# A change to a kernel

A Trainium2 kernel in raw Bass. Each change is traced through the code before it is run; then its result is given, and at the end why.

## The inputs

From the reference program:

~~~python
D_MODEL = 2048
BATCH = 1
SEQ = 512
DEPTH = 1
MIX_W = D_MODEL
POOL_W = MIX_W // 4
POOL_WINDOWS = (2, 4, 8, 16)
POOL_GROUP = POOL_W // len(POOL_WINDOWS)
GLA_W = MIX_W // 4
GLA_HEADS = 4
GLA_DV = GLA_W // GLA_HEADS
GLA_DK = GLA_DV // 2
GLA_RANK = 16
GLA_GATE_NORM = 16.0
GLA_CHUNK = 64
NSA_W = MIX_W // 2
NSA_HEAD_DIM = 64
NSA_HEADS = NSA_W // NSA_HEAD_DIM
NSA_GROUPS = 4
NSA_KV_W = NSA_GROUPS * NSA_HEAD_DIM
CMP_BLOCK = 32
CMP_STRIDE = 16
CMP_HIDDEN = 256
SLC_BLOCK = 64
N_SELECT = 16
WINDOW = 512
NSA_QBLOCK = 32
FORCE_BONUS = 100.0
FFN_HIDDEN = -(-8 * D_MODEL // (3 * 256)) * 256
EPS = 1e-6
IN_SIZES = (
    POOL_W,
    GLA_HEADS * GLA_DK,
    GLA_HEADS * GLA_DK,
    GLA_W,
    GLA_W,
    GLA_RANK,
    NSA_W,
    NSA_KV_W, NSA_KV_W,
    NSA_KV_W, NSA_KV_W,
    NSA_KV_W, NSA_KV_W,
    NSA_HEADS * 3,
)
IN_W = sum(IN_SIZES)
kernel_name = 'hybrid_pool_gla_nsa_block'
_drawn_inputs = setup_inputs
def setup_inputs(seed: int = 0) -> dict:
    key = jax.random.key(seed)
    ks = jax.random.split(key, 20)
    f32 = jnp.float32
    nrm = lambda k, shape, scale: jax.random.normal(k, shape, f32) * scale
    L, D = DEPTH, D_MODEL
    return {
        'x': nrm(ks[0], (BATCH, SEQ, D), 1.0),
        'c': nrm(ks[1], (BATCH, D), 1.0),
        'norm_mix_gain': 1.0 + nrm(ks[2], (L, D), 0.05),
        'norm_ffn_gain': 1.0 + nrm(ks[3], (L, D), 0.05),
        'w_mod': nrm(ks[4], (L, D, 6 * D), 0.5 * D ** -0.5),
        'b_mod': nrm(ks[5], (L, 6 * D), 0.02),
        'w_in': nrm(ks[6], (L, D, IN_W), D ** -0.5),
        'w_out': nrm(ks[7], (L, MIX_W, D), MIX_W ** -0.5),
        'pool_w': nrm(ks[8], (L, len(POOL_WINDOWS), POOL_GROUP, POOL_GROUP), POOL_GROUP ** -0.5),
        'pool_scale': 1.0 + nrm(ks[9], (L, POOL_W), 0.1),
        'gla_w_gk_up': nrm(ks[10], (L, GLA_RANK, GLA_HEADS * GLA_DK), GLA_RANK ** -0.5),
        'gla_b_gk': nrm(ks[11], (L, GLA_HEADS * GLA_DK), 0.02),
        'gla_norm_gain': 1.0 + nrm(ks[12], (L, GLA_DV), 0.05),
        'nsa_q_gain': 1.0 + nrm(ks[13], (L, NSA_HEAD_DIM), 0.05),
        'nsa_k_gain': 1.0 + nrm(ks[14], (L, 3, NSA_HEAD_DIM), 0.05),
        'nsa_cmp_pos': nrm(ks[15], (L, 2, CMP_BLOCK, NSA_HEAD_DIM), 0.02),
        'nsa_cmp_w1': nrm(ks[16], (L, 2, CMP_BLOCK * NSA_HEAD_DIM, CMP_HIDDEN), (CMP_BLOCK * NSA_HEAD_DIM) ** -0.5),
        'nsa_cmp_w2': nrm(ks[17], (L, 2, CMP_HIDDEN, NSA_HEAD_DIM), CMP_HIDDEN ** -0.5),
        'w_ffn_in': nrm(ks[18], (L, D, 2 * FFN_HIDDEN), D ** -0.5),
        'w_ffn_out': nrm(ks[19], (L, FFN_HIDDEN, D), FFN_HIDDEN ** -0.5),
    }
def setup_inputs(seed=0):
    import zlib
    import numpy as np
    out = dict(_drawn_inputs(seed))
    spreads = {}
    factors = {'norm_mix_gain': 4.135,
     'norm_ffn_gain': 3.877,
     'pool_scale': 4.072,
     'gla_w_gk_up': 3.573,
     'gla_b_gk': 38.889,
     'gla_norm_gain': 8.0,
     'nsa_q_gain': 8.0,
     'nsa_k_gain': 8.0,
     'nsa_cmp_pos': 34.26}
    for name, (base, spread) in spreads.items():
        noise = np.random.default_rng([zlib.crc32(name.encode()), seed]).standard_normal(out[name].shape)
        drawn = base * np.exp(spread * noise) if base else spread * noise
        out[name] = jnp.asarray(drawn.astype(out[name].dtype))
    for name, factor in factors.items():
        out[name] = (out[name] * factor).astype(out[name].dtype)
    return out
~~~

## The kernel

This version passes the check below. Parts that the changes do not touch are left out, as marked.

~~~python
from contextlib import ExitStack
import numpy as np
import concourse.bass as bass
from concourse import mybir
P = 128
D = 2048
S = 512
T = S // P
KD = D // P
U = 512
FFN = -(-8 * D // (3 * 256)) * 256
FG = FFN // (4 * P)
H, G, DH = 16, 4, 64
R = H // G
NCMP = 32
# ... lines 16 to 20 left out
FAR = 1e30
# ... lines 22 to 29 left out
V_C, V_GMIX, V_GFFN, V_B, V_GKB, V_PSC, V_SLOPE, V_POS, V_END = 0, 16, 32, 48, 144, 146, 150, 166, 198
# ... lines 31 to 38 left out
        self.eng, self.sem, self.n, self.off = eng, sem, 0, 0
# ... lines 40 to 48 left out
def layer_kernel(nc, xt, wstream, mstream, vecs, rows, tabs, cmp_tab, up, pool_w, w1, w2, out):
    with ExitStack() as ctx:
        def sem(name):
            return ctx.enter_context(nc.semaphore(name))
        place = [16512]
        def at(name, shape, dt=F32, offset=None):
            size = int(np.prod(shape[1:])) * 4
            if offset is None:
                offset = place[0]
                place[0] += -(-size // 32) * 32
            assert offset + size <= 229344, name
            return nc.alloc_sbuf_tensor_at(name, shape, dt, offset=offset)
# ... lines 61 to 72 left out
        KB = 1024
        xs_base = pbase + 56 * KB
        qk_base = xs_base + 4 * 2 * G * 544
        lg_base = qk_base + 16 * KB
        tab_base = lg_base + 2 * KB
        gate_base = tab_base + 8 * KB
        poolT = at("poolT", [P, 4, S], F32, pbase)
        u_tok = at("u_tok", [P, T, U], F32, pbase)
        v_tok = at("v_tok", [P, T, U], F32, pbase + 8 * KB)
        g_tok = at("g_tok", [P, T, U], F32, pbase + 16 * KB)
        q_tok = at("q_tok", [P, G, T, R * DH], F32, pbase + 24 * KB)
        kv_tok = [at(f"kv_tok{b}", [P, T, U], F32, pbase + (40 + 8 * b) * KB) for b in range(2)]
        xs = at("xs", [P, 2, G, 544], F32, xs_base)
        qkT = at("qkT", [P, 4, S], F32, qk_base)
        att = at("att", [P, T * LH, P], F32, qk_base + 8 * KB)
        lgT = at("lgT", [P, S], F32, lg_base)
        ptab = at("ptab", [P, 12, P], F32, tab_base)
        poolw = at("poolw", [P, 4 * P], F32, tab_base + 6 * KB)
# ... lines 91 to 96 left out
        rq = at("rq", [P, 2, 2 * T * R])
# ... lines 98 to 106 left out
        modx = at("modx", [P, 4, 2 * U], F32, xs_base)
        macc = at("macc", [P, U], F32, lg_base)
        pacc = [at(f"pacc{i}", [P, 3 * P], F32, pbase + (40 + 2 * i) * KB) for i in range(2)]
        pacc2 = [at(f"pacc2{i}", [P, 3 * P], F32, pbase + 44 * KB + i * 1536) for i in range(2)]
        place[0] = pbase + 24 * KB
# ... lines 112 to 114 left out
        gsq = at("gsq", [P, T, S], F32, pbase + 32 * KB)
        poolD = at("poolD", [P, 4, S], F32, pbase + 24 * KB)
        place[0] = pbase + 40 * KB
        bb = [at(f"bb{i}", [P, 2, S]) for i in range(2)]
        ee = [at(f"ee{i}", [P, 2, S]) for i in range(2)]
        kdN = at("kdN", [P, T, 2 * P], F32, pbase + 40 * KB)
        state = at("state", [P, 2, 2 * P], F32, pbase + 48 * KB)
        w1s = at("w1s", [P, KD, 2 * P], F32, qk_base)
        gt = at("gt", [P, 16, P], F32, pbase + 16 * KB)
        place[0] = tab_base
        bd = at("bd", [P, G, R * DH])
        kcT = at("kcT", [P, P])
        w2s = at("w2s", [P, 2, 2, DH])
        hid = at("hid", [P, 2, P])
        hrep = at("hrep", [P, 2, P])
        kcn = at("kcn", [P, 2, DH])
        nsq = at("nsq", [P, 2 * T * R * DH], F32, pbase + 16 * KB)
        qn = at("qn", [P, T, R, 2, DH], F32, xs_base)
# ... lines 133 to 151 stand in the diff
        den = at("den", [P, T, R, 3])
        coef = at("coef", [P, T, R, 3])
        mc = at("mc", [P, R])
        oacc = at("oacc", [P, 3, R * DH])
# ... lines 156 to 163 left out
        modg = at("modg", [P, 4, 2 * U], F32, pbase + 24 * KB)
# ... lines 165 to 167 left out
        flo = at("flo", [P, RING, U], F32R, hu_base + 16 * KB)
        fsum = at("fsum", [P, RING, U], F32, hu_base + 16 * KB)
# ... lines 170 to 176 left out
        ps = ctx.enter_context(nc.psum_tensor("ps", [P, 8, U], F32))
# ... lines 178 to 191 left out
        gla_const, nsa_const, dist_landed = sem("gla_const"), sem("nsa_const"), sem("dist_landed")
# ... lines 193 to 201 left out
        qk_var, qk_std, qk_norm = (sem(n) for n in ("qk_var", "qk_std", "qk_norm"))
        n_qk, n_tr, n_hi, n_lo = sem("n_qk"), sem("n_tr"), sem("n_hi"), sem("n_lo")
        kc_hi, kc_lo, bias_ready, rq_ready, pool_own = (sem(n) for n in (
# ... lines 205 to 212 stand in the diff
        f_diag, f_spread = sem("f_diag"), sem("f_spread")
        h_hi, h_lo, y_added, h_full, gate_act, drained = (sem(n) for n in (
            "h_hi", "h_lo", "y_added", "h_full", "gate_act", "drained"))
# ... lines 216 to 238 left out
        STEP_SPLIT = {step: u for u, step in enumerate(SPLIT_STEP) if step < 64}
        FIRST_SPLITS = len(STEP_SPLIT)
        UNIT_LOADS = [8, 9] + [SPLIT_STEP[2 * j] - 4 for j in range(2, 14) if SPLIT_STEP[2 * j] - 4 < 64]
        def pre_tile(m):
# ... lines 243 to 248 stand in the diff
            s_users.append(("unit", n))
            if (n - 3) // 32 + 1 < G and (n - 3) % 32 in PREP_AT and n >= 3:
                s_users.append(("prep", 6 * ((n - 3) // 32 + 1) + PREP_AT.index((n - 3) % 32)))
        s_place = {user: i for i, user in enumerate(s_users)}
        def s_bank(user):
            return s_place[user] % 3
        def prep_bank(g, step):
            return (4, 5, 6, 7, 2, 3)[step] if g == 0 else s_bank(("prep", 6 * g + step))
# ... lines 257 to 262 left out
        PLACE = ((0, 0), (1, 0), (3, 0), (2, 0), (0, 1), (2, 1), (1, 1))
# ... lines 264 to 266 left out
        class Round:
            def __init__(self, x, j=None):
                late = 0 if j is None or x < 2 else 16
                base = (0, 0, 0, 0, 0) if j is None else (32, 56, 16, 32, 40)
                self.unit = U_FFN + base[0] + 4 * x + late
# ... lines 272 to 288 left out
            def slot(self, n):
                return (self.unit + n) % RAW
            def landed(self, n):
                u = self.unit + n
                return raw_landed[u % RAW // 2], self.ahead(16 * (u // RAW + 1), 96)
        class Down(Round):
            def __init__(self, j, last=False):
                super().__init__(2, j)
                self.last = last
                self.unit -= 24 if last else 16
# ... lines 299 to 418 left out
        def _(pool):
            def low_parts(first, stop):
                with pool.Fori(first, stop) as i:
                    for r in range(8):
                        s = r % SPLIT
                        pool.wait_ge(unit_hi, 8 * i + r + 1)
                        nc.gpsimd.tensor_tensor(wlo[:, s, :], raw[:, r, :], whi[:, s, :].bitcast(F32),
                                                ALU.subtract).then_inc(unit_ready, 1)
            TT = nc.gpsimd.tensor_tensor
            def low_part(u):
                pool.wait_ge(unit_hi, u + 1)
                TT(wlo[:, u % SPLIT, :], raw[:, u % 8, :], whi[:, u % SPLIT, :].bitcast(F32),
                   ALU.subtract).then_inc(unit_ready, 1)
# ... lines 432 to 452 left out
            def gains(g):
                if g:
                    pool.wait_ge(n_tr, 6 * g)
                q_gain = row[:, R_QG:R_QG + DH].unsqueeze(1).to_broadcast([P, T * R, DH])
# ... lines 457 to 459 left out
                for b in range(2):
                    k_gain = row[:, R_KG + (1 + b) * DH:R_KG + (2 + b) * DH].unsqueeze(1).to_broadcast([P, T, DH])
# ... lines 462 to 466 left out
            def mod_row(n):
# ... lines 468 to 471 left out
                scal = cact[:, 2 * d + e:2 * d + e + 1].to_broadcast([P, U])
# ... lines 473 to 483 left out
            def add_branches(tile):
                pool.wait_ge(o_read, tile + 1)
                own(TT(oacc[:, 0, :], oacc[:, 0, :], oacc[:, 1, :], ALU.add))
                TT(q_tok[:, tile // T, tile % T, :], oacc[:, 0, :], oacc[:, 2, :], ALU.add).then_inc(o_saved, 1)
# ... lines 488 to 495 left out
            for tile in range(T * G):
                if tile == 2:
                    pool.wait_ge(rq_ready, 1)
                    q_j = q_tok[:, 2:4, :, :].rearrange("p g t (r d) -> p (g t r) d", d=DH)
                    TT(q_j, q_j, rq[:, 1, :].unsqueeze(2).to_broadcast([P, 2 * T * R, DH]), ALU.mult).then_inc(qk_norm, 1)
# ... lines 501 to 509 left out
            def low_block(at, i):
# ... lines 511 to 513 left out
                TT(flo[:, s, :], src, fhi[:, s, :].bitcast(F32), ALU.subtract).then_inc(low_pool, 1)
# ... lines 515 to 517 left out
            def low_down(at):
                for d in range(KD):
                    pool.wait_ge(blk_hi, at.blocks(d + 1))
                    s = at.ring(d)
                    TT(flo[:, s, :], raw[:, at.slot(d), :], fhi[:, s, :].bitcast(F32), ALU.subtract).then_inc(low_pool, 1)
# ... lines 523 to 534 left out
        def _(pe):
# ... lines 536 to 540 left out
            def token_block(u0, xH, xL, nk, bank, free, after, shifted):
                for k in range(nk):
                    s = k % SPLIT
                    pe.wait_ge(unit_ready, u0 + (k + 1))
                    for t in range(T):
# ... lines 546 to 550 left out
                        ins = passes(ps[:, bank + t, :], xH[:, k, tok], xL[:, k, tok], whi[:, s, :], wlo[:, s, :],
# ... lines 552 to 557 left out
            def value_block(u0, after):
                for j in range(8):
                    s = j % SPLIT
                    pe.wait_ge(unit_ready, u0 + (j + 1))
                    for kk in range(2):
                        k = 2 * j + kk
                        for c in range(2):
                            if k == 0:
                                pe.wait_ge(proj_saved, 12 + c + 1)
                            col = slice((2 * kk + c) * P, (2 * kk + c + 1) * P)
# ... lines 568 to 574 left out
            def first_piece(u, p):
# ... lines 576 to 580 left out
                if i < 4:
                    k, col, acc = 4 * kq + i, slice(p * P, (p + 1) * P), ps[:, p, :]
                    signals = k == KD - 1 and p < 3
                elif i == 4:
                    k, col, acc = 4 * kq + p, slice(p * 64, p * 64 + 64), ps[0:64, 4, :]
                    signals = False
                else:
                    k, col, acc = 4 * kq + 2 * (i - 5) + p // 2, slice(p * P, (p + 1) * P), ps[:, 5 + p % 2, :]
# ... lines 589 to 643 left out
            def sum_columns(q, bank):
                pe.wait_ge(mod_used, 8 * q + 8)
                pe.wait_ge(mod_read, q + 1)
                for j in range(4):
                    ins = nc.tensor.matmul(ps[:, bank, j:j + 1], macc[:, j * P:(j + 1) * P], ones[:, 0:1],
                                           start=True, stop=True)
                ins.then_inc(mod_summed, 1)
            def sum_pool_columns(bank):
                pe.wait_ge(mod_used, 120)
                for i in range(3):
                    for j in range(4):
                        ins = nc.tensor.matmul(ps[:, bank, 4 * i + j:4 * i + j + 1], pmod[i][:, j * P:(j + 1) * P],
# ... lines 656 to 672 left out
            def level_part(l, n):
                if l == 0:
                    q_, k_ = qkT[:, 0:2, :], qkT[:, 2:4, :]
                    pe.wait_ge(dve_gla, 1)
                    pe.wait_ge(act_gla, 2)
                else:
                    q_, k_ = qd[l % 2], kd[l % 2]
# ... lines 680 to 682 left out
                for c in range(4):
                    tok = slice((2 * (n // 2) + c // 2) * P, (2 * (n // 2) + c // 2 + 1) * P)
                    ins = nc.tensor.matmul(ps[:, 4 + n, c * P:(c + 1) * P], k_[p0:p0 + 64, c % 2, tok],
                                           q_[p0:p0 + 64, c % 2, tok], start=True, stop=True)
# ... lines 687 to 721 left out
            def pool_windows(g):
# ... lines 723 to 725 left out
                u_g = slice(g * P, (g + 1) * P)
                for t in range(T):
                    first = ptab[:, 3 * g + (0 if t == 0 else 1), :]
                    ins = nc.tensor.matmul(ps[:, 4 + g, t * P:(t + 1) * P], u_tok[:, t, u_g], first, start=True,
# ... lines 730 to 807 left out
            def s_free(user):
                if s_place[user] >= 3:
                    kind, i = s_users[s_place[user] - 3]
                    pe.wait_ge(s_saved if kind == "unit" else n_lo, i + 1)
            def prep(g, step):
                bank = prep_bank(g, step)
                if step == 0:
                    pe.wait_ge(n_qk, g + 1)
                if g == 0 and step >= 4:
                    pe.wait_ge(proj_saved, 36)
                if g:
                    s_free(("prep", 6 * g + step))
                for i in range(4):
                    if step < 2:
                        src = kn[:, i, step * P:(step + 1) * P]
                    else:
                        src = qn[:, step - 2, i, :, :].rearrange("p a d -> p (a d)")
                    ins = nc.tensor.transpose(ps[:, bank, i * P:(i + 1) * P], src, ident[:, :])
                ins.then_inc(n_tr, 1)
            def scores(n):
                g, t, r, b = units[n]
                if r == 0 and b == 0:
# ... lines 830 to 863 stand in the diff
                t = units[n][1]
                pe.wait_ge(p_ready, n + 1)
                if n == 0:
                    pe.wait_ge(n_lo, 6)
# ... lines 868 to 873 left out
            def values(n):
                g, t, r, b = units[n]
                pe.wait_ge(pt_saved, n + 1)
                if r == 0 and b == 0 and T * g + t >= 2:
                    pe.wait_ge(o_read, T * g + t - 1)
# ... lines 879 to 884 left out
            for step in range(6):
                prep(0, step)
            for n in range(3):
                scores(n)
            for n in range(NU + 4):
                tile, m = n // 8, n % 32
                if n + 3 < NU:
                    scores(n + 3)
                if n // 32 + 1 < G and m in PREP_AT:
                    prep(n // 32 + 1, PREP_AT.index(m))
                if n < NU:
# ... lines 896 to 902 stand in the diff
                if n % 8 == 3 and tile:
                    cmp_values(tile - 1)
            pe.wait_ge(o_saved, 16)
# ... lines 906 to 915 left out
            def weight_unit(u, s, bank, kq, xH, xL, nk, ready=None):
                pe.wait_ge(unit_ready, u + 1)
                for kk in range(4):
# ... lines 919 to 921 left out
                    col = slice(kk * P, (kk + 1) * P)
                    ins = passes(ps[:, bank, :], xH[:, k, :], xL[:, k, :], whi[:, s, col], wlo[:, s, col],
# ... lines 924 to 955 left out
            def wino_round(at, job, half, slot, entry=False, banks=None):
                for i in range(7):
# ... lines 958 to 967 left out
                    bank, side = PLACE[i]
                    acc = ps[:, 4 * slot + bank, side * HALF:(side + 1) * HALF]
                    for kp in range(4):
                        w = slice(kp * P, (kp + 1) * P)
# ... lines 972 to 978 left out
            def down_tile(at, d, bank, kk):
                s = at.ring(d)
                for k in kk:
                    col = slice(k * P, (k + 1) * P)
                    ins = passes(ps[:, bank, :], huH[:, k, :], huL[:, k, :], fhi[:, s, col], flo[:, s, col],
# ... lines 984 to 1027 left out
        def _(act):
            A = nc.scalar.activation
            def split(rounds, first, stop):
                for k in range(first, stop):
# ... lines 1032 to 1034 left out
                    A(whi[:, k % SPLIT, :], raw[:, k % 8, :], ACT.Copy).then_inc(unit_hi, 1)
# ... lines 1036 to 1043 left out
            def scale_rows(m):
                act.wait_ge(pre_landed[m % 8], 16 * (m // 8 + 1))
                part = pre_tile(m)[:, P:U]
                A(part, part, ACT.Copy, scale=cact[:, 2 * (m % 8):2 * (m % 8) + 1]).then_inc(mod_scaled, 1)
# ... lines 1048 to 1068 left out
            for dst, src in ((ptab[:, :, :].rearrange("p a b -> p (a b)"), tabs[:, 2 * P:14 * P]),
# ... lines 1070 to 1072 left out
                act.dma_start(dst, src).then_inc(gla_const, 16)
            split(0, FIRST_SPLITS, 29)
            for c in range(4):
# ... lines 1076 to 1079 left out
                A(qkT[:, c, :], ps[:, c, :], ACT.Copy, scale=DH ** -0.5 if c < 2 else 1.0).then_inc(proj_saved, 1)
            split(0, 29, 30)
            act.wait_ge(unit_used, used(26))
            A(lgT[0:64, :], ps[0:64, 4, :], ACT.Copy).then_inc(act_gla, 1)
            split(0, 30, 31)
            for c in range(2):
# ... lines 1086 to 1089 left out
                for a in range(2):
                    ins = A(xs[0:64, 0, 2 * c + a, 0:S], ps[a * 64:(a + 1) * 64, 5 + c, :], ACT.Copy)
                ins.then_inc(kc_saved, 1)
            split(0, 31, 32)
            def high(u):
# ... lines 1095 to 1097 left out
                A(whi[:, u % SPLIT, :], raw[:, u % 8, :], ACT.Copy).then_inc(unit_hi, 1)
            def save_tile(i, t):
# ... lines 1100 to 1103 left out
                if i == 3:
                    for a in range(2):
                        ins = A(xs[0:64, 1, 2 * t + a, 0:S], ps[a * 64:(a + 1) * 64, t, :], ACT.Copy)
                    ins.then_inc(proj_saved, 2)
                    return
                if i < 6:
                    dst = (u_tok, v_tok, g_tok, None, kv_tok[0], kv_tok[1])[i]
                    ins = A(dst[:, t, :], ps[:, t, :], ACT.Copy)
                else:
                    ins = A(q_tok[:, 2 * (i - 6):2 * (i - 5), t, :], ps[:, t, :].rearrange("p (g d) -> p g d", g=2),
                            ACT.Copy)
# ... lines 1115 to 1120 left out
            def repeat_hidden(g):
                for r in range(R):
                    ins = A(hrep[:, :, r * 32:(r + 1) * 32], hid[:, :, g * 32:(g + 1) * 32], ACT.Copy)
                ins.then_inc(c_act, 1)
            def beside(n):
# ... lines 1126 to 1128 left out
                elif n == 1:
                    act.wait_ge(dve_gla, 2)
                    A(ee[1][:, :, :], ee[0][:, :, :], ACT.Exp).then_inc(act_gla, 1)
                    act.wait_ge(act_gla, 3)
                    A(ee[1][:, :, :], ee[1][:, :, :], ACT.Ln, bias=1.0).then_inc(act_gla, 1)
                elif n in (7, 8, 11, 15, 19, 23, 27):
                    l = {7: 1, 8: 2, 11: 3, 15: 4, 19: 5, 23: 6, 27: 7}[n]
                    act.wait_ge(lev_e, l)
                    A(ee[l % 2][:, :, :], ee[l % 2][:, :, :], ACT.Exp).then_inc(lev_exp, 1)
                elif n == 31:
                    act.wait_ge(lev_e, 8)
                    A(ee[0][:, :, :], ee[0][:, :, :], ACT.Exp)
                    A(elast[:, :, :], elast[:, :, :], ACT.Exp)
                    A(ee[1][:, :, :], bb[1][:, :, :], ACT.Exp).then_inc(lev_exp, 1)
                elif n == 39:
                    act.wait_ge(kd_psum, 1)
                    for m in range(2):
                        A(kdN[:, 2 * m:2 * m + 2, :].rearrange("p a b -> p (a b)"), ps[:, 4 + m, :],
                          ACT.Copy).then_inc(kd_saved, 1)
# ... lines 1148 to 1158 left out
                elif 48 <= n < 52:
                    g = n - 48
                    act.wait_ge(pool_pe, g + 1)
                    A(poolD[:, g, :], ps[:, 4 + g, :], ACT.Copy).then_inc(pool_act, 1)
                    act.wait_ge(proj_saved, 13 + g)
                    A(g_tok[:, g, :], g_tok[:, g, :], ACT.Silu).then_inc(g_silu, 1)
                elif 52 <= n < 56:
                    g = n - 52
                    act.wait_ge(pool_pe, 5 + g)
                    A(poolT[:, g, :], ps[:, 4 + g, :], ACT.Copy,
                      scale=vec[:, V_PSC + g:V_PSC + g + 1]).then_inc(pool_act, 1)
# ... lines 1170 to 1177 left out
                elif n == 79:
                    act.wait_ge(c_out, 2)
                    A(kcT[:, :], ps[:, 7, 0:P], ACT.Copy).then_inc(c_dve, 1)
# ... lines 1181 to 1184 left out
                elif 88 <= n < 92:
# ... lines 1186 to 1188 left out
                    for r in range(R):
                        ins = A(bd[r * 32:(r + 1) * 32, g, r * DH:(r + 1) * DH],
                                ps[r * 32:(r + 1) * 32, 6 + g % 2, 0:DH], ACT.Copy)
# ... lines 1192 to 1201 left out
            for i in range(8):
                last = block_units(i) - 1
                for k in range(last + 1):
# ... lines 1205 to 1208 left out
                    high(u + 4)
# ... lines 1210 to 1214 left out
                    else:
                        beside(KD * i + k)
            o = 2 * P
            act.dma_start(dist[:, :], tabs[:, o + 20 * P:o + 24 * P]).then_inc(dist_landed, 16)
# ... lines 1219 to 1225 stand in the diff
                w = (t + 1) * P
                act.wait_ge(s_saved, n + 1)
                if n >= 2:
                    act.wait_ge(pt_psum, n - 1)
                A(pbuf[:, n % 2, 0:w], sbuf[:, n % 4, 0:w], ACT.Exp, bias=mneg[:, n % 32:n % 32 + 1], scale=-1.0,
                  accum_out=den[:, t, r, 1 + b:2 + b]).then_inc(p_ready, 1)
            def save_pt(n):
                w = (units[n][1] + 1) * P
                act.wait_ge(pt_psum, n + 1)
                if n >= 2:
                    act.wait_ge(pv_done, n - 1)
# ... lines 1237 to 1247 stand in the diff
                if n + 1 < NU:
                    exps(n + 1)
                if n < NU:
# ... lines 1251 to 1257 stand in the diff
                if n == 16:
                    act.wait_ge(qk_var, 3)
                    A(rq[:, 1, :], rq[:, 1, :], ACT.Sqrt).then_inc(qk_std, 1)
            act.wait_ge(o_saved, 16)
            for k in range(KD):
# ... lines 1263 to 1267 left out
                A(mixH[:, k, :], src, ACT.Copy).then_inc(m_hi, 1)
# ... lines 1269 to 1285 left out
            def high_block(at, i):
# ... lines 1287 to 1293 left out
                A(fhi[:, at.ring(i), :], src, ACT.Copy).then_inc(blk_hi, 1)
# ... lines 1295 to 1297 left out
            def high_down(at, first, stop):
                for d in range(first, stop):
                    act.wait_ge(*at.landed(d))
                    free_block(act, at, d)
                    A(fhi[:, at.ring(d), :], raw[:, at.slot(d), :], ACT.Copy).then_inc(blk_hi, 1)
# ... lines 1303 to 1308 left out
            def high_combos(r):
                act.wait_ge(f_hi, 8 * r + 8)
                for i in range(7):
# ... lines 1312 to 1318 left out
                    A(hfH[r][:, c, :, :], src, ACT.Copy).then_inc(t_hi, 1)
            def copy_first(slot, out, used, ready=None):
# ... lines 1321 to 1323 left out
                A(out, ps[:, 4 * slot, 0:HALF], ACT.Copy).then_inc(copied, 1)
# ... lines 1325 to 1331 left out
            def high_hidden(n, p):
                act.wait_ge(h_full, n + 1)
                A(huH[:, 2 * p:2 * p + 2, :], hfull[:, 2 * p:2 * p + 2, :], ACT.Copy).then_inc(h_hi, 1)
# ... lines 1335 to 1341 left out
            A(spread[:, :], ps[:, 7, :], ACT.Copy).then_inc(spread_saved, 1)
# ... lines 1343 to 1388 left out
        def _(dve):
# ... lines 1390 to 1441 left out
            def row_low(k):
                dve.wait_ge(hm_hi, k + 1)
                sh = 8 * (k // 4) + k % 4
                V.scalar_tensor_tensor(out=hmL[:, k, :], in0=xT[:, k, :], scalar=modc[:, sh:sh + 1],
                                       in1=hmH[:, k, :].bitcast(F32), op0=ALU.add,
                                       op1=ALU.subtract).then_inc(hm_ready, 1)
# ... lines 1448 to 1474 left out
            def finish_mod(q, bank):
                dve.wait_ge(mod_summed, q + 1)
                V.tensor_tensor(modc[:, bass.ds(32 + 4 * (q - 8), 4)], ps[:, bank, 0:4],
# ... lines 1478 to 1495 left out
            own(V.scalar_tensor_tensor(out=bb[1][:, :, :], in0=z[:, :, :], scalar=0.0, in1=ee[1][:, :, :],
                                       op0=ALU.min, op1=ALU.subtract))
            own(V.tensor_scalar(bb[0][:, :, :], bb[1][:, :, :], 1.0 / 16.0, None, ALU.mult))
            cur = 0
            for step in (1, 2, 4, 8, 16, 32, 64):
                a = bb[cur][:, :, :].rearrange("p f (t s) -> p (f t) s", t=T)
                b = bb[1 - cur][:, :, :].rearrange("p f (t s) -> p (f t) s", t=T)
                V.tensor_tensor(b[:, :, step:P], a[:, :, step:P], a[:, :, 0:P - step], ALU.add)
                own(V.tensor_copy(b[:, :, 0:step], a[:, :, 0:step]))
# ... lines 1505 to 1509 left out
            def decay(l):
# ... lines 1511 to 1513 left out
                ref = b[:, :, 0, hs - 1:hs].to_broadcast([P, S // hs, hs])
                if l >= 3:
                    dve.wait_ge(lev_qk, l - 2)
                V.tensor_tensor(e[:, :, 0, :], ref, b[:, :, 0, :], ALU.subtract)
                V.tensor_tensor(e[:, :, 1, :], b[:, :, 1, :], ref, ALU.subtract).then_inc(lev_e, 1)
# ... lines 1519 to 1528 left out
            def copies(l):
                for t in range(T):
                    dve.wait_ge(lev_att, 4 * l + t + 1)
                    mask = gmask[:, l:l + 1, :].bitcast(U32).to_broadcast([P, LH, P])
# ... lines 1533 to 1551 left out
            V.tensor_tensor(e, b[:, :, P - 1:P].to_broadcast([P, 2 * T, P]), b, ALU.subtract).then_inc(lev_e, 1)
# ... lines 1553 to 1581 left out
            for t in range(T):
                o = v_tok[:, t, :].rearrange("p (h d) -> p h d", h=LH)
                own(V.tensor_tensor(o, o, rstd[:, 4 * t:4 * t + 4].unsqueeze(2).to_broadcast([P, LH, P]), ALU.mult))
                own(V.tensor_tensor(o, o, row[:, R_GLA:R_GLA + P].unsqueeze(1).to_broadcast([P, LH, P]), ALU.mult))
# ... lines 1586 to 1649 left out
            for b in range(2):
                k_b = kv_tok[b][:, :, 0:G * DH].rearrange("p t (g d) -> p t g d", g=G)
                r_b = rk[:, b, :].rearrange("p (t g) -> p t g", t=T).unsqueeze(3).to_broadcast([P, T, G, DH])
# ... lines 1653 to 1668 left out
            V.tensor_tensor(q_0, q_0, rq[:, 0, :].unsqueeze(2).to_broadcast([P, 2 * T * R, DH]), ALU.mult).then_inc(qk_norm, 1)
            def square_queries(half):
                q_h = q_tok[:, 2:4, 2 * half:2 * half + 2, :]
                own(V.tensor_tensor(nsq2[:, :, :, :], q_h, q_h, ALU.mult))
                dst = rq[:, 1, :].rearrange("p (g t r) -> p g t r", g=2, t=T)[:, :, 2 * half:2 * half + 2, :]
                own(V.tensor_reduce(dst.rearrange("p g t r -> p g (t r)"),
# ... lines 1675 to 1678 left out
                dve.wait_ge(qk_std, 3)
                own(V.reciprocal(rq[:, 1, :], rq[:, 1, :]))
                V.tensor_scalar(rq[:, 1, :], rq[:, 1, :], -DH ** -0.5, None, ALU.mult).then_inc(rq_ready, 1)
            def first_low(step):
# ... lines 1683 to 1690 stand in the diff
            def prep_parts(g, step):
                bank = prep_bank(g, step)
# ... lines 1693 to 1722 stand in the diff
                own(V.tensor_reduce(den[:, t, :, 0], pc[:, :].rearrange("p (r n) -> p r n", r=R), AX.X, ALU.add))
                own(V.tensor_scalar(den[:, t, :, 0], den[:, t, :, 0], 1e-30, None, ALU.max))
            def combine(tile):
                g, t = tile // T, tile % T
# ... lines 1727 to 1731 left out
                dve.wait_ge(cpv_done, tile + 1)
                if tile:
                    dve.wait_ge(o_saved, tile)
                for b in range(3):
                    src = ps[:, 7, 256:512] if b == 0 else ps[:, 5 + t % 2, (b - 1) * 256:b * 256]
                    ins = V.tensor_tensor(oacc[:, b, :].rearrange("p (r d) -> p r d", r=R),
                                          src.rearrange("p (r d) -> p r d", r=R),
                                          coef[:, t, :, b:b + 1].to_broadcast([P, R, DH]), ALU.mult)
# ... lines 1740 to 1748 stand in the diff
                dve.wait_ge(s_psum, n + 1)
                if n < 8 and b == 0:
                    dve.wait_ge(bias_ready, r + 1)
# ... lines 1752 to 1766 stand in the diff
                    cmp_soft(tile - 1)
                if n % 8 == 5 and tile:
                    cmp_sum(tile - 1)
                if n % 8 == 7 and tile:
                    combine(tile - 1)
                if n // 32 + 1 < G and m >= 26:
                    r, b = units[n][2:]
                    if b == 0 or r == R - 1:
# ... lines 1775 to 1781 left out
            for k in range(KD):
                dve.wait_ge(m_hi, k + 1)
                src = poolT[:, k, :] if k < 4 else ps[:, 4 + k % 4, :]
                V.tensor_tensor(mixL[:, k, :], src, mixH[:, k, :].bitcast(F32), ALU.subtract).then_inc(m_lo, 1)
            def finish_pool_mod(bank):
                dve.wait_ge(mod_summed, 15)
                V.tensor_tensor(modc[:, 48:60], ps[:, bank, 0:12], vec[:, V_B + 48:V_B + 60], ALU.add).then_inc(mod_read, 3)
# ... lines 1789 to 1806 left out
            def make_sum(at, n):
# ... lines 1808 to 1811 left out
                if n == 0:
                    dve.wait_ge(*at.landed(0))
                    dve.wait_ge(*at.landed(2))
                    ins = V.tensor_tensor(out, a11, a21, ALU.subtract)
                elif n == 1:
                    ins = V.tensor_tensor(out, a21, a22, ALU.add)
                elif n == 2:
                    dve.wait_ge(sums_made, at.sums(2))
                    ins = V.tensor_tensor(out, fsum[:, at.ring(3), :], a11, ALU.subtract)
                else:
                    dve.wait_ge(sums_made, at.sums(3))
                    ins = V.tensor_tensor(out, a12, fsum[:, at.ring(4), :], ALU.subtract)
                ins.then_inc(sums_made, 1)
            def low_block(at, i):
# ... lines 1826 to 1830 left out
                V.tensor_tensor(flo[:, s, :], src, fhi[:, s, :].bitcast(F32), ALU.subtract).then_inc(low_dve, 1)
# ... lines 1832 to 1844 left out
            def drain(slot, out, job):
                def part(i):
                    bank, side = PLACE[i]
                    return ps[:, 4 * slot + bank, side * HALF:(side + 1) * HALF]
# ... lines 1849 to 1864 left out
            def hidden_low(n, p):
                dve.wait_ge(h_hi, n + 1)
                V.tensor_tensor(huL[:, 2 * p:2 * p + 2, :], hfull[:, 2 * p:2 * p + 2, :],
                                huH[:, 2 * p:2 * p + 2, :].bitcast(F32), ALU.subtract).then_inc(h_lo, 1)
# ... lines 1869 to 1885 left out
            def combine_blocks(r, c, a, b):
                V.tensor_tensor(hfT[r][:, c, :, :], a, b, ALU.subtract).then_inc(t_made, 1)
            def low_combo(r, i):
# ... lines 1889 to 1891 left out
                V.tensor_tensor(hfL[r][:, c, :, :], src, hfH[r][:, c, :, :].bitcast(F32), ALU.subtract).then_inc(t_low, 1)
# ... lines 1893 to 1939 left out
            def add_down(at, g, d):
                dve.wait_ge(blk_used, at.blocks(d + 1))
                dve.wait_ge(y_added, 16 * g + (d + 4))
                bank = d if at.last and d < 4 else 4 + d % 4
                V.scalar_tensor_tensor(out=x1T[:, d, :], in0=ps[:, bank, :],
# ... lines 1945 to 1987 left out
def shape_tables():
# ... lines 1989 to 1993 left out
        own = (s_ == t_).astype(np.float32)
# ... lines 1995 to 1999 left out
    away = np.where(away >= 0, away, FAR)
    tabs = np.concatenate([np.eye(P), np.ones((P, P))] + bands + masks + [away], axis=1).astype(np.float32)
    slopes = np.asarray([2.0 ** (-8.0 * (h + 1) / H) for h in range(H)], dtype=np.float32)
    n = np.arange(NCMP)
    gap = (np.arange(S)[:, None] - (n * CST + 31)[None, :]).astype(np.float32)
    bias = slopes[None, :, None] * gap[:, None, :]
    bias = np.where((gap >= 0)[:, None, :] & (n < NCMP - 1), bias, np.float32(FAR)).astype(np.float32)
    cmp_tab = bias.reshape(T, P, H * NCMP).transpose(1, 0, 2).reshape(P, T * H * NCMP)
# ... lines 2008 to 2080 left out
~~~

## The check

Each version is built for the chip and then run in the instruction-level simulator with its race detector on. The run must end, and the outputs must be finite and agree with the reference within bounds. A version can fail by a data race, a semaphore race, a deadlock, NaN or inf, wrong values, a read of memory that it has not written, or a refusal by the build. The simulator fills memory that was never written with NaN and refuses most reads of bytes that still belong to an earlier tile.

## Change 1, to the kernel above

~~~diff
--- before.py
+++ after.py
@@ -133,19 +133,17 @@
         kn = at("kn", [P, T, 4 * DH], F32, xs_base + 8 * KB)
         nsq2 = at("nsq2", [P, 2, 2, R * DH], F32, xs_base + 12 * KB)
         pmod = [at(f"pmod{i}", [P, U], F32, (gate_base, gate_base + 2 * KB, xs_base + 12 * KB)[i]) for i in range(3)]
-        kcA = at("kcA", [P, P], F32R, xs_base + 16 * KB)
-        kcB = at("kcB", [P, P], F32R, xs_base + 16 * KB + 512)
         place[0] = abase
         cmpb = at("cmpb", [P, T, H * NCMP])
         dist = at("dist", [P, S])
         qs = [at("qs0", [P, T, S], F32R), at("qs1", [P, T, S], F32R, pbase + 16 * KB)]
-        kA = [at(f"kA{i}", [P, 2, S], F32R) for i in range(2)]
-        kB = [at(f"kB{i}", [P, 2, S], F32R) for i in range(2)]
+        kA = [at(f"kA{i}", [P, NCMP + 2 * S], F32R) for i in range(2)]
+        kB = [at(f"kB{i}", [P, NCMP + 2 * S], F32R) for i in range(2)]
         biasT = at("biasT", [P, R, S])
         sbuf = at("sbuf", [P, 4, S])
         pbuf = at("pbuf", [P, 2, S])
         pT = at("pT", [P, 2, S])
-        sc = at("sc", [P, R * NCMP])
+        sc = at("sc", [P, 2, R * NCMP])
         pc = at("pc", [P, R * NCMP])
         pcT = at("pcT", [P, P])
         mneg = at("mneg", [P, T * R * 2])
@@ -205,8 +203,8 @@
             "kc_hi", "kc_lo", "bias_ready", "rq_ready", "pool_own"))
         s_psum, s_saved, p_ready, pt_psum, pt_saved, pv_done = (sem(n) for n in (
             "s_psum", "s_saved", "p_ready", "pt_psum", "pt_saved", "pv_done"))
-        cs_psum, cs_ready, cp_ready, cpt_psum, cpt_saved, cpv_done, o_read, o_saved = (sem(n) for n in (
-            "cs_psum", "cs_ready", "cp_ready", "cpt_psum", "cpt_saved", "cpv_done", "o_read", "o_saved"))
+        cs_psum, cs_part, cs_ready, cp_ready, cpt_psum, cpt_saved, cpv_done, o_read, o_saved = (sem(n) for n in (
+            "cs_psum", "cs_part", "cs_ready", "cp_ready", "cpt_psum", "cpt_saved", "cpv_done", "o_read", "o_saved"))
         m_psum, m_hi, m_lo, mixed = sem("m_psum"), sem("m_hi"), sem("m_lo"), sem("mixed")
         x1_landed, x1_ready, x1_sq, x1_summed, u_ready, f_var, f_std, f_v, f_hi, f_ready = (sem(n) for n in (
             "x1_landed", "x1_ready", "x1_sq", "x1_summed", "u_ready", "f_var", "f_std", "f_v", "f_hi", "f_ready"))
@@ -243,6 +241,10 @@
             return modw[:, m % 8, :] if m % 8 < 4 else modx[:, m % 8 - 4, :]
         units = [(g, t, r, b) for g in range(G) for t in range(T) for r in range(R) for b in range(2)]
         NU = len(units)
+        def branch_keys(tile, b):
+            return tile[:, NCMP + b * S:NCMP + (b + 1) * S]
+        def cmp_beside(t, b):
+            return b == 0 and t < T - 1
         PREP_AT = (9, 13, 17, 21, 25, 29)
         s_users = []
         for n in range(NU):
@@ -830,34 +832,38 @@
                     pe.wait_ge(n_lo, 6 * g + t + 3)
                 if n < 3:
                     pe.wait_ge(proj_saved, 36)
+                    if n == 0:
+                        pe.wait_ge(kc_lo, 1)
                     if n == 2:
                         pe.wait_ge(n_lo, 5)
                 else:
                     s_free(("unit", n))
-                w = (2 * P, 2 * P, 3 * P, S)[t]
+                if cmp_beside(t, b):
+                    first, w = 0, (2 * P, 2 * P + NCMP, 3 * P + NCMP)[t]
+                else:
+                    first, w = NCMP + b * S, (2 * P, 2 * P, 3 * P, S)[t]
                 q_ = qs[g % 2][:, t, r * P:(r + 1) * P]
                 bank = s_bank(("unit", n))
-                nc.tensor.matmul(ps[:, bank, 0:w], q_, kA[g % 2][:, b, 0:w], start=True, stop=False)
-                nc.tensor.matmul(ps[:, bank, 0:w], q_, kB[g % 2][:, b, 0:w], start=False,
+                nc.tensor.matmul(ps[:, bank, 0:w], q_, kA[g % 2][:, first:first + w], start=True, stop=False)
+                nc.tensor.matmul(ps[:, bank, 0:w], q_, kB[g % 2][:, first:first + w], start=False,
                                  stop=True).then_inc(s_psum, 1)
             def cmp_scores(tile):
                 g, t = tile // T, tile % T
-                if tile:
-                    pe.wait_ge(o_read, tile)
-                else:
-                    pe.wait_ge(kc_lo, 1)
-                key = slice(g * NCMP, (g + 1) * NCMP)
+                if g:
+                    pe.wait_ge(cs_ready, tile - T + 1)
                 for r in range(R):
                     q_ = qs[g % 2][:, t, r * P:(r + 1) * P]
                     dst = ps[:, 7, r * NCMP:(r + 1) * NCMP]
-                    nc.tensor.matmul(dst, q_, kcA[:, key], start=True, stop=False)
-                    ins = nc.tensor.matmul(dst, q_, kcB[:, key], start=False, stop=True)
+                    nc.tensor.matmul(dst, q_, kA[g % 2][:, 0:NCMP], start=True, stop=False)
+                    ins = nc.tensor.matmul(dst, q_, kB[g % 2][:, 0:NCMP], start=False, stop=True)
                 ins.then_inc(cs_psum, 1)
             def cmp_transpose(tile):
                 pe.wait_ge(cp_ready, tile + 1)
                 nc.tensor.transpose(ps[:, 7, P:2 * P], pc[:, :], ident[:, :]).then_inc(cpt_psum, 1)
             def cmp_values(tile):
                 pe.wait_ge(cpt_saved, tile + 1)
+                if tile:
+                    pe.wait_ge(o_read, tile)
                 nc.tensor.matmul(ps[:, 7, 256:512], pcT[:, :], bd[:, tile // T, :], start=True,
                                  stop=True).then_inc(cpv_done, 1)
             def transposes(n):
@@ -896,7 +902,7 @@
                     transposes(n)
                 if 1 <= n <= NU:
                     values(n - 1)
-                if n % 8 == 6 and n < NU:
+                if n % 32 == 30 and n < NU:
                     cmp_scores(tile)
                 if n % 8 == 2 and tile:
                     cmp_transpose(tile - 1)
@@ -1219,7 +1225,7 @@
             act.dma_start(cmpb[:, :, :].rearrange("p a b -> p (a b)"), cmp_tab).then_inc(nsa_const, 16)
             def first_high(step):
                 act.wait_ge(n_tr, step + 1)
-                dst = kA[0][:, step, :] if step < 2 else qs[0][:, step - 2, :]
+                dst = branch_keys(kA[0], step) if step < 2 else qs[0][:, step - 2, :]
                 A(dst, ps[:, prep_bank(0, step), :], ACT.Copy).then_inc(n_hi, 1)
             def exps(n):
                 g, t, r, b = units[n]
@@ -1237,11 +1243,12 @@
                 A(pT[:, n % 2, 0:w], ps[:, 3 + n % 2, 0:w], ACT.Copy).then_inc(pt_saved, 1)
             for step in range(6):
                 first_high(step)
+                if step == 0:
+                    A(kA[0][:, 0:NCMP], kcT[:, 0:NCMP], ACT.Copy).then_inc(kc_hi, 1)
             act.wait_ge(dist_landed, 16)
             for r in range(R):
                 A(biasT[:, r, :], dist[:, :], ACT.Copy,
                   scale=vec[:, V_SLOPE + r:V_SLOPE + r + 1]).then_inc(bias_ready, 1)
-            A(kcA[:, :], kcT[:, :], ACT.Copy).then_inc(kc_hi, 1)
             exps(0)
             for n in range(NU + 3):
                 tile, m = n // 8, n % 32
@@ -1251,7 +1258,7 @@
                     save_pt(n)
                 if n % 8 == 1 and tile:
                     act.wait_ge(cs_ready, tile)
-                    A(pc[:, :], sc[:, :], ACT.Exp, scale=-1.0).then_inc(cp_ready, 1)
+                    A(pc[:, :], sc[:, (tile - 1) % 2, :], ACT.Exp).then_inc(cp_ready, 1)
                 if n % 8 == 2 and tile:
                     act.wait_ge(cpt_psum, tile)
                     A(pcT[:, :], ps[:, 7, P:2 * P], ACT.Copy).then_inc(cpt_saved, 1)
@@ -1683,8 +1690,8 @@
                 bank = prep_bank(0, step)
                 dve.wait_ge(n_hi, step + 1)
                 if step < 2:
-                    V.tensor_tensor(kB[0][:, step, :], ps[:, bank, :],
-                                    kA[0][:, step, :].bitcast(F32), ALU.subtract).then_inc(n_lo, 1)
+                    V.tensor_tensor(branch_keys(kB[0], step), ps[:, bank, :],
+                                    branch_keys(kA[0], step).bitcast(F32), ALU.subtract).then_inc(n_lo, 1)
                 else:
                     low = qs[0][64:128, step - 2, :]
                     V.tensor_tensor(low, ps[64:128, bank, :], low.bitcast(F32), ALU.subtract).then_inc(n_lo, 1)
@@ -1693,30 +1700,43 @@
                 dve.wait_ge(n_tr, 6 * g + step + 1)
                 if step == 0 and g >= 2:
                     dve.wait_ge(s_psum, 32 * (g - 1))
-                    dve.wait_ge(cs_psum, T * (g - 1))
-                high = kA[g % 2][:, step, :] if step < 2 else qs[g % 2][:, step - 2, :]
+                    dve.wait_ge(cs_psum, g - 1)
+                if step == 0:
+                    own(V.tensor_copy(kA[g % 2][:, 0:NCMP], kcT[:, g * NCMP:(g + 1) * NCMP]))
+                    V.tensor_tensor(kB[g % 2][:, 0:NCMP], kcT[:, g * NCMP:(g + 1) * NCMP],
+                                    kA[g % 2][:, 0:NCMP].bitcast(F32), ALU.subtract).then_inc(kc_lo, 1)
+                high = branch_keys(kA[g % 2], step) if step < 2 else qs[g % 2][:, step - 2, :]
                 own(V.tensor_copy(high, ps[:, bank, :]))
                 if step < 2:
-                    V.tensor_tensor(kB[g % 2][:, step, :], ps[:, bank, :],
-                                    kA[g % 2][:, step, :].bitcast(F32), ALU.subtract).then_inc(n_lo, 1)
+                    V.tensor_tensor(branch_keys(kB[g % 2], step), ps[:, bank, :],
+                                    branch_keys(kA[g % 2], step).bitcast(F32), ALU.subtract).then_inc(n_lo, 1)
                 else:
                     low = qs[g % 2][64:128, step - 2, :]
                     V.tensor_tensor(low, ps[64:128, bank, :], low.bitcast(F32), ALU.subtract).then_inc(n_lo, 1)
             def bias(g, r):
                 own(V.tensor_scalar(biasT[:, r, :], dist[:, :], vec[:, V_SLOPE + g * R + r:V_SLOPE + g * R + r + 1],
                                     None, ALU.mult))
+            def cmp_part(tile, r, bank):
+                g, t = tile // T, tile % T
+                if tile == 0 and r == 0:
+                    dve.wait_ge(nsa_const, 16)
+                if tile >= 2 and r == 0:
+                    dve.wait_ge(cp_ready, tile - 1)
+                V.tensor_tensor(sc[:, tile % 2, r * NCMP:(r + 1) * NCMP], ps[:, bank, 0:NCMP],
+                                cmpb[:, t, (g * R + r) * NCMP:(g * R + r + 1) * NCMP], ALU.add).then_inc(cs_part, 1)
             def cmp_soft(tile):
                 g, t = tile // T, tile % T
-                dve.wait_ge(nsa_const, 16)
-                dve.wait_ge(cs_psum, tile + 1)
-                if tile:
-                    dve.wait_ge(cp_ready, tile)
-                own(V.tensor_tensor(sc[:, :], ps[:, 7, 0:R * NCMP], cmpb[:, t, g * R * NCMP:(g + 1) * R * NCMP], ALU.add))
-                s3 = sc[:, :].rearrange("p (r n) -> p r n", r=R)
+                s_tile = sc[:, tile % 2, :]
+                if t < T - 1:
+                    dve.wait_ge(cs_part, R * (3 * g + t + 1))
+                else:
+                    dve.wait_ge(cs_psum, g + 1)
+                    dve.wait_ge(cp_ready, tile - 1)
+                    own(V.tensor_tensor(s_tile, ps[:, 7, 0:R * NCMP], cmpb[:, t, g * R * NCMP:(g + 1) * R * NCMP], ALU.add))
+                s3 = s_tile.rearrange("p (r n) -> p r n", r=R)
                 own(V.tensor_reduce(mc[:, :], s3, AX.X, ALU.min))
-                own(V.tensor_scalar(mc[:, :], mc[:, :], 1e-6 * FAR, None, ALU.min))
-                V.tensor_tensor(s3, s3, mc[:, :].unsqueeze(2).to_broadcast([P, R, NCMP]),
-                                ALU.subtract).then_inc(cs_ready, 1)
+                V.scalar_tensor_tensor(out=s3, in0=mc[:, :].unsqueeze(2).to_broadcast([P, R, NCMP]), scalar=1e-6 * FAR,
+                                       in1=s3, op0=ALU.min, op1=ALU.subtract).then_inc(cs_ready, 1)
             def cmp_sum(tile):
                 t = tile % T
                 dve.wait_ge(cp_ready, tile + 1)
@@ -1740,9 +1760,10 @@
                 ins.then_inc(o_read, 1)
             for step in range(6):
                 first_low(step)
-            def compressed_low():
-                dve.wait_ge(kc_hi, 1)
-                V.tensor_tensor(kcB[:, :], kcT[:, :], kcA[:, :].bitcast(F32), ALU.subtract).then_inc(kc_lo, 1)
+                if step == 0:
+                    dve.wait_ge(kc_hi, 1)
+                    V.tensor_tensor(kB[0][:, 0:NCMP], kcT[:, 0:NCMP], kA[0][:, 0:NCMP].bitcast(F32),
+                                    ALU.subtract).then_inc(kc_lo, 1)
             def reduce_scores(n):
                 g, t, r, b = units[n]
                 m, w = n % 32, (t + 1) * P
@@ -1752,15 +1773,17 @@
                 if n >= 4:
                     dve.wait_ge(p_ready, n - 3)
                 dve.sem_inc(dve_steps, 1)
-                V.tensor_tensor_reduce(out=sbuf[:, n % 4, 0:w], in0=ps[:, s_bank(("unit", n)), 0:w], in1=biasT[:, r, S - w:S],
+                bank, first = s_bank(("unit", n)), 0
+                if cmp_beside(t, b):
+                    cmp_part(T * g + t, r, bank)
+                    first = NCMP
+                V.tensor_tensor_reduce(out=sbuf[:, n % 4, 0:w], in0=ps[:, bank, first:first + w], in1=biasT[:, r, S - w:S],
                                        scale=1.0, scalar=3e38, op0=ALU.add, op1=ALU.min,
                                        accum_out=mneg[:, m:m + 1]).then_inc(s_saved, 1)
             for n in range(NU + 8):
                 tile, m = n // 8, n % 32
                 if n < NU:
                     reduce_scores(n)
-                if n == 2:
-                    compressed_low()
                 if 0 <= n - 3 < NU - 32 and (n - 3) % 32 in PREP_AT:
                     prep_parts((n - 3) // 32 + 1, PREP_AT.index((n - 3) % 32))
                 if n % 8 == 2 and tile:
~~~

### Trace

1. Hunks in order.
 - Buffers: `kcA`/`kcB` go. `kA`/`kB` become `[P, NCMP + 2 * S]` (1056 fp32 elements), `sc` gets two slots.
 - Semaphores: `cs_part` is added.
 - Helpers: `branch_keys`, `cmp_beside`.
 - PE: `scores` takes a joint range for t<3, b=0. `cmp_scores` runs only at n%32==30 with a new wait. `cmp_values` waits on `o_read`.
 - ACT: `first_high` writes through `branch_keys`, `kc_hi` comes earlier, and the exp of `sc` loses `scale=-1.0`.
 - DVE: `first_low`, `prep_parts`, the new `cmp_part`, `cmp_soft`, the `kc_lo` sites and `reduce_scores` change.

2. Space. Four key tiles grow by 128 bytes each and `sc` by 512, so the region from `abase` grows by 1024 bytes. The start and the following tiles are partly left out, so the total cannot be formed, and the growth is small.

3. Do the joint columns line up? Compressed keys occupy 0:32, branch 0 occupies 32:544, branch 1 occupies 544:1056.
 - t=0: w=256 gives 32 compressed keys plus 224 branch keys; `reduce_scores` reads 32:160.
 - t=1: w=288, read 32:288.
 - t=2: w=416, read 32:416.
 - t=3 or b=1: `first = NCMP + b * S`, read from column 0, w at most 512, exactly one bank.
 Each written range covers its read range and stays inside 512 fp32 columns.

4. Who writes the compressed keys of group 0? ACT waits `n_tr` for 1, writes `branch_keys(kA[0], 0)`, then `A(kA[0][:, 0:NCMP], kcT[:, 0:NCMP]...)` raises `kc_hi`. DVE waits `kc_hi` 1, writes `kB[0][:, 0:NCMP]` and raises `kc_lo`. PE waits `kc_lo` 1 at n=0. ACT had no need of PE scores before that, so there is no cycle.

5. Groups 1 to 3. DVE copies `kcT[:, g*NCMP:(g+1)*NCMP]` under `own`, then subtracts into `kB`. PE's `scores` at r=0, b=0 waits `n_lo` for 6g+t+3. Those increments come from later DVE instructions, and the Trainium skill's page on TensorE gives VectorE a strict FIFO queue; a dependent `own` copy also sits between. Is the old content still being read? For g=2 DVE waits `s_psum` 32 and `cs_psum` 1: units 0..31 and the single separate compressed matmul set of group 0. For g=3 the numbers are 64 and 2. Both reader sets are covered.

6. `kcT` is now read as late as DVE trip 76 (g=3, step 0). It lies at `tab_base` + 4 KiB, just after `bd`, which the value matmuls read to the end. `pmod[0]` and `pmod[1]` lie from `gate_base` up, 8 KiB above `tab_base`, and `pmod[2]` lies at `xs_base` + 12 KiB, in the bytes of `xs`. No printed writer touches `kcT` in that span; some tile definitions are left out.

7. Arithmetic of `cmp_soft`. Old: sc − min(mc, 1e24), then exp with scale −1. New: min(mc, 1e24) − sc, then exp with scale 1. These are the same numbers. A fully masked row gives 1e24 − 1e30, and exp gives 0. Output and in1 coincide element by element; in0 is a free-dimension broadcast, and both inputs start at partition 0, so the quadrant rule holds.

8. `sc` slots. Tile 2 overwrites slot 0: `cmp_part` at unit 16 waits `cp_ready` 1, the exp of tile 0. Tile 3 goes through `cmp_soft` at trip 34 and waits `cp_ready` 2, the exp of tile 1. Tile 15 waits 14. ACT produces value k after `cs_ready` k, which DVE raised eight or more trips earlier, so no cycle forms.

9. `cs_part` counts. Tile 0 waits for 4, tile 2 for 12, tile 4 (g=1, t=0) for 16; tile 3 adds none. Increments come at r=0..3 of b=0. By trip 10, units 8 and 10 have raised it to 6, but all come from one in-order queue, so value 4 means tile 0's four parts. `cmpb` is guarded by `nsa_const` at the first part. The parts read the score bank before the same unit's `s_saved`, so `s_free` still protects that bank.

10. Bank 7 is shared: columns 0:128 scores, 128:256 the transpose, 256:512 values. The removed lines were `pe.wait_ge(o_read, tile)` in `cmp_scores`; the replacement is `if g: pe.wait_ge(cs_ready, tile - T + 1)`. The `o_read` wait now stands in `cmp_values`. The bytes are then safe: `cmp_scores(7)` waits `cs_ready` 4, so `cmp_soft(3)` has read 0:128, and `cmp_values(3)` waits `o_read` 3.

11. Is the bank safe too? PE trip 30 issues `cmp_scores(3)`, writing `ps[:, 7, 0:128]`; g=0 means no wait at all. DVE trip 31 runs `combine(2)`, reading `ps[:, 7, 256:512]` with b=0. What orders them?
 - `combine(2)` waits `cpv_done` 3, raised at PE trip 27, and `o_saved` 2: it does not wait for `cmp_scores(3)`.
 - PE's last `o_read` waits before it are in `values(24)`, for 2, and `cmp_values(2)`, for 2. Neither covers `combine(2)`, whose `o_read` value is 3.
 - `scores(33)` on trip 30 has user three places back: order 31, 32, prep 5, 33, so it waits `s_saved` 32. That ends `reduce_scores(31)`, after which DVE may go straight into `combine(2)` while PE issues `transposes(30)`, `values(29)` and `cmp_scores(3)`.
 - `transposes(30)` needs `p_ready` 31 and `values(29)` needs `pt_saved` 30; both depend on DVE only through unit 30.
 So nothing orders the PE write and the DVE read. The Trainium skill's PSUM page says a TensorE write and a VectorE read in one bank and quadrant at once raise `PSUM_COLLISION`, even on disjoint columns, and that guarding must be by bank and quadrant.

12. Later groups: `cmp_scores(7)` at PE trip 62 waits `cs_ready` 4, raised near DVE trip 34; `combine(6)` at trip 63 is again unordered. Tiles 11 and 15 repeat it. The other bank-7 writers close: `cmp_transpose(t)` waits `cp_ready` t+1, behind `cmp_soft(t)` at DVE trip 8t+10, after `combine(t-1)` at 8t+7. `cmp_values` follows ACT's copy through `cpt_saved` and carries the `o_read` wait.

13. Weighing. Layout, counts, numbers and slot reuse hold. The fault that stands is the lost bank ordering between `cmp_scores(3)` and `combine(2)`, first met in group 0 and close in time on an ordinary schedule. The bytes are disjoint, so a detector that compares only bytes would let it by, and values would stay right; that is the remaining chance of passing. The forecast is a PSUM bank conflict.

Verdict before the run: it fails with a data race (chance of passing: 36 in 100).

### Result

The version failed with a data race.

~~~text
PsumBankConflict: PSUM bank conflict (core 0): PE WRITE(ps) and the earlier DVE READ(ps) both use PSUM bank 7, partitions 0-31, and nothing orders them: the earlier instruction is DVE instruction #530 and engine PE is only synchronized with DVE instructions through #527.
Prior Instruction I-22068 : DVE TensorTensor wait:S[o_saved]>=2 out=[dt.float32@oacc_139_set:[[768, 128], [1, 256]]] in=[dt.float32@ps_set+3840:[[4096, 128], [1, 256]], dt.float32@coef_137_set+24:[[48, 128], [3, 4], [0, 64]]] op=AluOpType.mult 
Current Instruction I-5497 :  PE Matmult out=[dt.float32@ps_set+3584:[[4096, 128], [1, 32]]] in=[dt.float32r@kA0_124_set:[[1056, 128], [1, 32]], dt.float32r@qs0_122_set+1536:[[2048, 128], [1, 128]]] start_tensor_calc=True stop_tensor_calc=False tile_size=(128, 128) tile_position=(0, 0) 
~~~

## Trying a fix

Step 11 found this fault. In the message, PE's Matmult into bank 7 is `cmp_scores(3)` and DVE instruction #530 is the bank-7 read of `combine(2)`, recognisable by `o_saved` 2. PE is synchronized only through #527. Waiting for `o_read` 3 before the matmul supplies the lost order.

~~~diff
--- before.py
+++ after.py
@@ -850,6 +850,5 @@
             def cmp_scores(tile):
                 g, t = tile // T, tile % T
-                if g:
-                    pe.wait_ge(cs_ready, tile - T + 1)
+                pe.wait_ge(o_read, tile)
                 for r in range(R):
                     q_ = qs[g % 2][:, t, r * P:(r + 1) * P]
~~~

`cmp_scores` now runs only for tiles 3, 7, 11 and 15, each behind `combine(tile - 1)`. That wait also covers `cmp_soft(tile - 4)`, earlier in the DVE queue, so the `cs_ready` wait is not needed. No cycle is expected: `combine(2)` at DVE trip 31 needs `cpv_done` 3 from PE trip 27 and no result of `cmp_scores(3)`. The remaining risk is a second fault in the joint score columns or left-out code, which weighs little. Chance of passing: 89 in 100.

The patched version passed the check.

The pass bears out the fault and the forecast; the patched version was not run on a chip. The patch cures it: the order is restored in all four `cmp_scores` calls. It gives up the overlap of those matmuls, and of the PE work queued behind them, with `combine(tile - 1)`. Issuing `cmp_scores` on a later trip, with the same wait, is another place. The `o_read` wait in `cmp_values` adds no order, with or without the patch: `cmp_values(t)` already comes after `cmp_soft(t)`, which stands behind `combine(t - 1)` in the DVE queue.

## Why change 1 failed

The deciding rule stands on the Trainium skill's PSUM page: a TensorE write and a VectorE read in one bank and quadrant must be ordered, even on disjoint columns. Before the change, `pe.wait_ge(o_read, tile)` in `cmp_scores` supplied that order; its replacement protected only the bytes.

On a chip. By the PSUM page a chip would be harmed if the two overlap in time: an error and mostly wrong read data. That is not run.

The trace in hindsight. The trace's forecast was right, and step 11 decided it. Step 8 holds a false number: of `cs_ready` it says "which DVE raised eight or more trips earlier". For `cmp_part` the distance is six: `cmp_soft(0)` runs at DVE trip 10 and tile 2's first part at trip 16. The conclusion that no cycle forms still holds. The first result settles step 13's doubt: the detector does judge by bank. Step 12's repeats at tiles 7, 11 and 15 were not reported by the failing run, and the restored wait covers them in the patched version. Step 6 rested partly on left-out lines.

To carry over. When a wait is moved from one PSUM access to another, or replaced by one that only protects the bytes, check every other engine's access to the same bank and quadrant, even on disjoint columns, including the first group where the new wait is skipped.
